# A change to a kernel

A Trainium2 kernel in Tile. Each change is traced through the code before it is run; then its result is given, and at the end why.

## The inputs

From the reference program:

~~~python
D_MODEL = 1024
BATCH = 1
SEQ = 256
DEPTH = 1
MEM_LEN = 256
HEAD_DIM = 64
N_HEADS = D_MODEL // HEAD_DIM
N_KV_GROUPS = 4
HEADS_PER_GROUP = N_HEADS // N_KV_GROUPS
CMP_BLOCK = 32
CMP_STRIDE = 16
SEL_BLOCK = 64
SEL_TOP_N = 16
WINDOW = 512
Q_BLOCK = 128
SEL_Q_CHUNK = 16
CONV_CH = D_MODEL
CONV_WIDTH = 31
X_HEADS = 4
X_HEAD_DIM = D_MODEL // X_HEADS
D_FF = int(math.ceil(8 * D_MODEL / 3 / 256)) * 256
REL_BUCKETS = 32
REL_MAX_DIST = 128
EPS = 1e-6
SPLIT_SIZES = (
    2 * CONV_CH,
    N_HEADS * HEAD_DIM,
    N_KV_GROUPS * HEAD_DIM,
    N_KV_GROUPS * HEAD_DIM,
    N_KV_GROUPS * HEAD_DIM,
    N_KV_GROUPS * HEAD_DIM,
    N_KV_GROUPS * HEAD_DIM,
    N_KV_GROUPS * HEAD_DIM,
    3 * N_HEADS,
    D_MODEL,
    D_MODEL,
)
N_IN = sum(SPLIT_SIZES)
SPLIT_POINTS = tuple(int(v) for v in np.cumsum(SPLIT_SIZES)[:-1])
D_MIX = D_MODEL
D_A = D_MIX // 2
D_B = D_MIX - D_A
A_GROUPS = 8
A_GROUP_DIM = D_A // A_GROUPS
CHUNK = 128
B_HEADS = 8
N_KEYS = 128
def setup_inputs(seed=0):
    out = dict(first_inputs(seed))
    for name, value in second_inputs(seed + 1).items():
        if name != "x":
            out[name + "_2"] = value
    return out
def setup_inputs(seed=0):
    import zlib
    import numpy as np
    out = dict(_drawn_inputs(seed))
    spreads = {}
    factors = {'norm_mix_g': 3.104,
     'conv_ln_g': 2.726,
     'norm_x_g': 6.649,
     'ln_v_g_2': 10.55,
     'ln_v_b_2': 9.861,
     'b_spatial_2': 10.412,
     'out_norm_a_g_2': 10.774,
     'out_norm_b_g_2': 10.305,
     'norm2_g_2': 9.936,
     'final_norm_g_2': 8.178,
     'conv_dw_b': 3.234,
     'conv_ln_b': 4.726,
     'norm_ffn_g': 4.305}
    for name, (base, spread) in spreads.items():
        noise = np.random.default_rng([zlib.crc32(name.encode()), seed]).standard_normal(out[name].shape)
        drawn = base * np.exp(spread * noise) if base else spread * noise
        out[name] = __import__('jax').numpy.asarray(drawn.astype(out[name].dtype))
    for name, factor in factors.items():
        out[name] = (out[name] * factor).astype(out[name].dtype)
    return out
~~~

## The kernel

This version passes the check below. Parts that the changes do not touch are left out, as marked.

~~~python
import math
from collections import deque
from contextlib import ExitStack
import numpy as np
import concourse.bass as bass
import concourse.tile as tile
from concourse import mybir
from concourse._compat import with_exitstack
from concourse.masks import make_identity
F32 = mybir.dt.float32
F32R = mybir.dt.float32r
U32 = mybir.dt.uint32
BF16 = mybir.dt.bfloat16
ACTF = mybir.ActivationFunctionType
# ... lines 15 to 17 left out
P = 128
S = 256
D = 1024
KK = D // P
DFF = 2816
EPS = 1e-6
NEG = -1e30
CW = 31
N_CMP = 15
N_EXP = 16384
CF = 2048
class Stream:
    def __init__(self, nc, raws, pairs, chunks, plain):
        self.nc, self.free, self.pairs, self.chunks, self.plain = nc, list(raws), pairs, chunks, plain
        self.n_loaded = self.n_split = self.n_used = 0
        self.raw, self.parts, self.late = deque(), deque(), []
        self.ahead = len(pairs) - 1
        self.kept = self.retired = None
    def load(self):
        while self.free and self.n_loaded < len(self.chunks):
            src = self.chunks[self.n_loaded][1]
            buf = self.free.pop(0)
            n = src.shape[1]
            self.nc.sync.dma_start(out=buf[:, 0:n], in_=src)
            self.raw.append((buf, n))
            self.n_loaded += 1
    def release(self, buf):
        if buf is self.retired:
            self.retired = None
        else:
            self.free.append(buf)
# ... lines 49 to 54 left out
    def split(self, upto):
        while self.n_split < min(upto, len(self.chunks)):
            self.load()
            buf, n = self.raw.popleft()
            raw = buf[:, 0:n]
            if self.chunks[self.n_split][0] in self.plain:
                self.parts.append(raw)
                self.kept = buf
            else:
                pair = self.pairs.pop(0)
                self.pairs.append(pair)
                hi, lo = (t[:, 0:n] for t in pair)
                self.nc.scalar.copy(out=hi, in_=raw)
                self.nc.vector.tensor_tensor(out=lo, in0=raw, in1=hi.bitcast(F32), op=ALU.subtract)
                self.parts.append((hi, lo))
                self.release(buf)
                self.load()
            self.n_split += 1
    def give_back(self):
        self.release(self.kept)
        self.load()
    def add_pair(self, pair):
        self.pairs.insert(0, pair)
        self.ahead += 1
    def drop_pair(self, pair):
        self.pairs = [p for p in self.pairs if p is not pair]
        self.ahead -= 1
    def flush(self):
        late, self.late = self.late, []
        for f in late:
            f()
    def defer(self, f):
        self.late.append(f)
    def next(self, name, ahead=None):
        assert self.chunks[self.n_used][0] == name, (self.chunks[self.n_used][0], name)
        self.split(self.n_used + 1 + (self.ahead if ahead is None else ahead))
        self.n_used += 1
        self.flush()
        return self.parts.popleft()
def drive(g):
    return next(g, "end") != "end"
@with_exitstack
def tile_model(ctx: ExitStack, tc: tile.TileContext, I: dict, out: bass.AP, dbg=None):
    nc = tc.nc
    V, A, T = nc.vector, nc.scalar, nc.tensor
    ctx.enter_context(tc.manual_schedule())
    bg = deque()
    def run_bg(budget):
        while bg and budget > 0:
            cost, f = bg.popleft()
            f()
            budget -= cost
# ... lines 107 to 112 left out
    const = ctx.enter_context(tc.tile_pool(name="const", bufs=1))
    xnt_p = ctx.enter_context(tc.tile_pool(name="xnt", bufs=1))
    ps_mm = ctx.enter_context(tc.tile_pool(name="ps_mm", bufs=4, space=PSUM))
# ... lines 116 to 118 left out
    def listed(*names):
        for nm in names:
            if isinstance(nm, tuple):
                nm, at = nm
                chunks.append((nm, I[nm][at]))
            elif len(I[nm].shape) == 2:
# ... lines 125 to 135 stand in the diff
    raws = fixed(const, 3, F32, "raw")
    dense = ctx.enter_context(ExitStack())
    par = dense.enter_context(tc.tile_pool(name="par", bufs=1))
    st = Stream(nc, raws, list(zip(his, los)), chunks, ("mem", "cmp_w1"))
    def mm_tile():
        return ps_mm.tile([P, 512], F32, tag="mm", name="mm")
    def tp_tile():
        return ps_tp.tile([P, 512], F32, tag="tp", name="tp")
    ident = const.tile([P, P], F32, name="ident")
    make_identity(nc, ident)
    expo = const.tile([P, 2], F32, name="expo")
    nc.gpsimd.memset(expo, -0.5)
    x_dram = tc.dram_tile([P, 2, D], F32, name="x_dram")
    def split3(hi, lo, src):
        A.copy(out=hi, in_=src)
        V.tensor_tensor(out=lo, in0=src, in1=hi.bitcast(F32), op=ALU.subtract)
# ... lines 152 to 173 left out
    def cols2(name, ah, al, evac, ahead=None):
        w = st.next(name, ahead)
        ps = mm_tile()
        form2(ps[:, 0:S], w, ah, al, 0)
        yield
        form2(ps[:, S:2 * S], w, ah, al, 1)
        st.defer(lambda: evac(ps))
        yield
    def cols1(name, ah, al, evac):
        pp = [mm_tile(), mm_tile()]
        for c in range(2):
            w = st.next(name)
            for tt in range(2):
                form1(pp[tt], w, ah, al, 4 * c, 4, tt, 0, 512, c == 0, c == 1)
                if c == 1:
                    st.defer(lambda tt=tt: evac(tt, pp[tt]))
                yield
# ... lines 191 to 197 stand in the diff
            for tt in range(2):
                for hf in range(2):
                    form1(pp[tt][hf], w, ah, al, 2 * c, 2, tt, hf * 512, 512, c == 0, False)
        c = n_chunks - 2
        w0 = st.next(name)
        w1 = st.next(name, 0)
        for tt in range(2):
            for hf in range(2):
# ... lines 206 to 220 stand in the diff
    def rms_scale(pool, dst, src, width, gain):
        junk = pool.tile([P, D], BF16, tag="junk", bufs=1, name="junk")
        ss = pool.tile([P, 1], F32, tag="ss", name="ss")
        A.activation(out=junk[:, 0:width], in_=src, func=ACTF.Square, accum_out=ss)
        rstd_of(ss, ss, 1.0 / width, 1)
        V.scalar_tensor_tensor(out=dst, in0=src, scalar=ss, in1=gain, op0=ALU.mult, op1=ALU.mult)
    def transpose_split(src, hh, hl, tt, by=None):
        for c in range(0, KK, 4):
            ps = tp_tile()
            for k in range(4):
                o, i = ps[:, k * P:(k + 1) * P], src[:, (c + k) * P:(c + k + 1) * P]
                if by is None:
                    T.transpose(out=o, in_=i, identity=ident)
                else:
                    T.matmul(out=o, lhsT=i, rhs=by, start=True, stop=True)
            pv = ps.rearrange("p (k t) -> p k t", k=4)
            a = hh[:, c:c + 4, tt * P:(tt + 1) * P]
            b = hl[:, c:c + 4, tt * P:(tt + 1) * P]
            A.copy(out=a, in_=pv)
            V.tensor_tensor(out=b, in0=pv, in1=a.bitcast(F32), op=ALU.subtract)
    res = dense.enter_context(tc.tile_pool(name="res", bufs=1))
    ht_p = dense.enter_context(tc.tile_pool(name="ht", bufs=1))
    wk = dense.enter_context(tc.tile_pool(name="wk", bufs=2))
    def x_tile():
# ... lines 245 to 251 stand in the diff
        return t
    def new_ht():
        hh = ht_p.tile([P, KK, S], F32R, tag="hh", name="hh")
# ... lines 255 to 261 stand in the diff
            c = slice(hf * 512, (hf + 1) * 512)
# ... lines 263 to 283 stand in the diff
    cbias = m1.tile([P, 2, 16, 16], F32, name="cbias")
# ... lines 285 to 301 stand in the diff
    brev = []
    for n, tag in enumerate(("cacc", "qT")):
# ... lines 304 to 309 stand in the diff
    for n, nm in enumerate(("conv_dw_b", "conv_ln_g", "conv_ln_b")):
        nc.gpsimd.dma_start(out=cvec[:, n, :], in_=I[nm])
    cm0 = m1.tile([P, 16], F32, name="cm0")
# ... lines 313 to 316 left out
    nc.gpsimd.dma_start(out=cpos, in_=I["cmp_pos"])
    cw2 = m1.tile([64, 2, 64], F32, name="cw2")
    nc.gpsimd.dma_start(out=cw2, in_=I["cmp_w2"])
# ... lines 320 to 357 stand in the diff
    def conv_tap(j, w):
        V.scalar_tensor_tensor(out=cacc[:, j, :], in0=vpad[:, j, w:w + S], scalar=dww[:, j, w:w + 1],
# ... lines 360 to 366 stand in the diff
                for w in range(CW):
                    for i in (j - 1, j):
                        bg.append((0.4, (lambda i=i: conv_first(i)) if w == 0 else (lambda i=i, w=w: conv_tap(i, w))))
# ... lines 370 to 375 stand in the diff
    nsa = res.tile([P, 2, D], F32, tag="x", name="nsa")
    nsah = nsa.rearrange("p t (h d) -> p t h d", h=16)
    zkv = m1.tile([P, 2, 4, S], F32, tag="ynew", name="zkv")
# ... lines 379 to 385 stand in the diff
                nc.gpsimd.dma_start(out=zkv[0:64, n, g, :], in_=src)
                nc.gpsimd.dma_start(out=zkv[64:P, n, g, 0:S - 1], in_=src[:, 1:S])
        return evac
    for n in range(2):
        all_of(cols2("w_c", hh, hl, z_evac(n)), 1.2)
    qT = m1.tile([P, 8, S], F32, tag="qT", name="qT")
# ... lines 392 to 397 stand in the diff
    nc.gpsimd.memset(zs, 0.0)
    cw1 = st.next("cmp_w1").rearrange("p (n l e) -> p n l e", n=2, l=16)
    def compress():
# ... lines 401 to 410 left out
        w2d = m2.tile([P, 4, P], F32, tag="pT", name="w2d")[0:64, 0, :].rearrange("p (a d) -> p a d", a=2)
        V.tensor_copy(out=w2d, in_=bc(cw2[:, 0:1, :], [64, 2, 64]))
        ps = tp_tile()
        T.matmul(out=ps[:, 0:64], lhsT=w2d.rearrange("p a d -> p (a d)"),
                 rhs=zs[:, 0, :, :].rearrange("p g n -> p (g n)"), start=True, stop=True)
        V.tensor_copy(out=kcT.rearrange("p g n -> p (g n)"), in_=ps[:, 0:64])
        for hf in range(2):
            zr = m2.tile([P, 4, P], F32, tag="pT", name="zr")[0:64, 0, :].rearrange("p (h n) -> p h n", h=8)
# ... lines 419 to 421 left out
            T.matmul(out=ps[:, 0:64], lhsT=zr.rearrange("p h n -> p (h n)"), rhs=cw2[:, 1, :], start=True, stop=True)
            V.tensor_tensor(out=vbd[:, hf, :, :], in0=bc(ps[:, 0:64].unsqueeze(1), [P, 8, 64]),
                            in1=bc(bd16.unsqueeze(2), [P, 8, 64]), op=ALU.mult)
# ... lines 425 to 438 stand in the diff
                            in1=cbias[:, tt].rearrange("p (g e r) n -> p g e (r n)", g=2, e=2)[:, :, e], op=ALU.add)
        mx = m2.tile([P, 16], F32, tag="cmx", name="cmx")
        V.tensor_reduce(out=mx, in_=sc, axis=AX.X, op=ALU.max)
        V.tensor_tensor(out=sc, in0=sc, in1=bc(mx.unsqueeze(2), [P, 16, 16]), op=ALU.subtract)
        A.activation(out=sc, in_=sc, func=ACTF.Exp)
# ... lines 444 to 447 left out
        V.tensor_reduce(out=sm, in_=sc, axis=AX.X, op=ALU.add)
        V.tensor_scalar(out=sm, in0=sm, scalar1=1e-30, scalar2=None, op0=ALU.max)
        V.reciprocal(out=sm, in_=sm)
# ... lines 451 to 464 stand in the diff
    vsw = m1.tile([P, 2, 2, S], F32, name="vsw")
    cp = compress()
    for _ in cols1("w_v", hh, hl, lambda tt, ps: A.copy(out=vsw[:, tt, :, :].rearrange("p b n -> p (b n)"), in_=ps)):
# ... lines 468 to 471 left out
    for tt in range(2):
        ps = mm_tile()
# ... lines 474 to 479 left out
        A.activation(out=gate[:, tt, :], in_=ps[:, 0:48], func=ACTF.Sigmoid)
# ... lines 481 to 483 left out
    def attention():
        jobs = [(g, tt, r) for g in range(4) for tt in (1, 0) for r in range(4)]
        state = {}
        def scores(job):
# ... lines 488 to 491 left out
            T.matmul(out=sv, lhsT=qT[po:po + 64, (g // 2) * 4 + r, tt * P:(tt + 1) * P],
                     rhs=ksw[po:po + 64, g // 2, :, 0:n], start=True, stop=True)
            if r == 0:
# ... lines 495 to 501 stand in the diff
                                       op0=ALU.add, op1=ALU.min, accum_out=mx[:, br:br + 1])
                A.activation(out=pr[:, br, 0:n], in_=sn[:, br, 0:n], func=ACTF.Exp, scale=-1.0,
                             bias=mx[:, br:br + 1], accum_out=state["sums"][:, r, br:br + 1])
            return job, pr, state["sums"]
        def transposed(job, pr, sums):
            g, tt, r = job
            nk = tt + 1
            tps = tp_tile()
            for br in range(2):
                for c in range(nk):
                    o = (br * nk + c) * P
                    T.transpose(out=tps[:, o:o + P], in_=pr[:, br, c * P:(c + 1) * P], identity=ident)
            pT = m2.tile([P, 4, P], F32, tag="pT", name="pT").rearrange("p c q -> p (c q)")[:, 0:2 * nk * P]
            A.copy(out=pT, in_=tps[:, 0:2 * nk * P])
            return job, pT.rearrange("p (b c q) -> p b c q", b=2, c=nk), sums
        def values(job, pv, sums):
# ... lines 518 to 526 left out
            if r == 3:
# ... lines 528 to 531 left out
                tmp = m2.tile([P, 4, 2, 64], F32, tag="sn", name="pvs")
                V.tensor_tensor(out=tmp.rearrange("p h b d -> p (h b) d"), in0=acc.rearrange("p h b d -> p (h b) d"),
                                in1=bc(cf.rearrange("p h b -> p (h b)").unsqueeze(2), [P, 8, 64]), op=ALU.mult)
# ... lines 535 to 570 stand in the diff
    sq = m1.tile([P, 4096], F32, tag="bias", name="sq")[:, 0:2048].rearrange("p (j t) -> p j t", j=KK)
    gens = [cols1("w_g", hh, hl, gate_evac(n)) for n in range(2)]
    mps = tp_tile()
    mm3(mps[:, 0:S], [(ones_c, cacc[:, j, :]) for j in range(KK)])
    V.tensor_tensor(out=cacc, in0=cacc, in1=bc(mps[:, 0:S].unsqueeze(1), [P, KK, S]), op=ALU.subtract)
    A.activation(out=sq, in_=cacc, func=ACTF.Square)
    all_of(gens[0])
    vps = tp_tile()
    for tt in range(2):
# ... lines 580 to 591 stand in the diff
    ch = m1.tile([P, KK, S], F32R, tag="vpad", name="ch")
    cl = m1.tile([P, KK, S], F32R, tag="qT", name="cl")
    for j in range(0, KK, 4):
        split3(ch[:, j:j + 4], cl[:, j:j + 4], cacc[:, j:j + 4])
    while drive(gens[1]):
        pass
    def conv_evac(tt, hf, ps):
        c = slice(hf * 512, (hf + 1) * 512)
# ... lines 600 to 607 stand in the diff
    mix.close()
    ext = dense.enter_context(tc.tile_pool(name="ext", bufs=1))
    pair_x = tuple(fixed(ext, 1, F32R, nm)[0] for nm in ("hi_x", "lo_x"))
    st.add_pair(pair_x)
    xat = dense.enter_context(ExitStack())
    xa1 = xat.enter_context(tc.tile_pool(name="xa1", bufs=1))
    xa2 = xat.enter_context(tc.tile_pool(name="xa2", bufs=2))
# ... lines 615 to 621 stand in the diff
    ol_ = xa1.tile([P, KK, S], F32R, name="xol")
    xq = {}
    def x_query(h):
        w = st.next("xq_w")
        ps = tp_tile()
# ... lines 627 to 629 left out
        A.activation(out=t.rearrange("p c t -> p (c t)"), in_=ps, func=ACTF.Copy, scale=1.0 / 16)
# ... lines 631 to 633 left out
        ps = tp_tile()
        sv = ps.rearrange("p (t m) -> p t m", t=2)
        for tt in range(2):
            mm3(sv[:, tt, :], [(q[:, c, tt * P:(tt + 1) * P], xk[:, 2 * h + c, :]) for c in range(2)])
        mx = xa2.tile([P, 2], F32, tag="xmx", name="xmx")
        V.tensor_reduce(out=mx, in_=sv, axis=AX.X, op=ALU.max, negate=True)
        pr = xa2.tile([P, 2, S], F32, tag="xpr", name="xpr")
        sm = xa2.tile([P, 2], F32, tag="xsm", name="xsm")
        for tt in range(2):
            A.activation(out=pr[:, tt, :], in_=sv[:, tt, :], func=ACTF.Exp, bias=mx[:, tt:tt + 1], accum_out=sm[:, tt:tt + 1])
        V.reciprocal(out=sm, in_=sm)
        for tt in range(2):
# ... lines 646 to 648 left out
        tps = tp_tile()
        tv = tps.rearrange("p (c t q) -> p c t q", c=2, t=2)
        for tt in range(2):
            for c in range(2):
                T.transpose(out=tv[:, c, tt, :], in_=pr[:, tt, c * P:(c + 1) * P], identity=ident)
        pT = xa2.tile([P, 2, S], F32, tag="xpT", name="xpT")
        A.copy(out=pT.rearrange("p c q -> p (c q)"), in_=tps)
        return pT
    def x_values(h, pT):
        ops = tp_tile()
# ... lines 659 to 662 left out
    xo = [[mm_tile() for _ in range(2)] for _ in range(2)]
    def x_out(c):
        w = st.next("xo_w")
        for tt in range(2):
# ... lines 667 to 670 left out
    for h in range(4):
        pr = x_scores(h)
# ... lines 673 to 675 left out
            x_out(h - 1)
        pT = x_transposed(pr)
        x_values(h, pT)
# ... lines 679 to 689 stand in the diff
    f1 = ffn.enter_context(tc.tile_pool(name="f1", bufs=1))
    f2 = ffn.enter_context(tc.tile_pool(name="f2", bufs=2))
    fh = f1.tile([P, DFF // P, S], F32R, name="fh")
    fl_ = f1.tile([P, DFF // P, S], F32R, name="fl")
    def ffn_evac(j):
        def evac(ps):
            hid = f2.tile([P, S], F32, tag="hid", name="hid")
            A.activation(out=hid, in_=ps[:, 0:S], func=ACTF.Silu)
            V.tensor_tensor(out=hid, in0=hid, in1=ps[:, S:2 * S], op=ALU.mult)
            split3(fh[:, j, :], fl_[:, j, :], hid)
        return evac
    for j in range(DFF // P):
        all_of(cols2("ffn_in_w", hh, hl, ffn_evac(j)))
    g_f = f1.tile([P, D], F32, name="g_f")
    A.dma_start(out=g_f, in_=I["final_norm_g"].partition_broadcast(P))
# ... lines 705 to 720 stand in the diff
    s1 = b2.enter_context(tc.tile_pool(name="s1", bufs=1))
    s2 = b2.enter_context(tc.tile_pool(name="s2", bufs=2))
    mixo = s1.tile([P, 2, D], F32, name="mixo")
# ... lines 724 to 731 left out
    gv512 = s1.tile([P, 4, 512], F32, name="gv512")
    for n, nm in enumerate(("ln_v_g_2", "ln_v_b_2", "out_norm_a_g_2", "out_norm_b_g_2")):
        nc.gpsimd.dma_start(out=gv512[:, n, :], in_=I[nm].partition_broadcast(P))
    dqT = res.tile([P, 2, 4, S], F32, tag="xk", name="dqT")
# ... lines 736 to 741 stand in the diff
            A.activation(out=src.rearrange("p h a d -> p (h a d)"), in_=ps, func=ACTF.Copy, scale=0.125 if n == 0 else 1.0)
            dst = s2.tile([P, 8, 2, 32], F32, tag="rdst", name="rdst")
            cos = bc(rope[:, tt, 0:1, :], [P, 8, 32])
# ... lines 745 to 765 left out
        for _ in cols1("w_qkv_2", hh, hl, rope_evac(n)):
# ... lines 767 to 770 left out
    for _ in cols1("w_qkv_2", hh, hl, lambda tt, ps: A.copy(out=dv[:, tt, :], in_=ps)):
# ... lines 772 to 776 left out
    def dilated():
        jobs = [(tt, h) for tt in range(2) for h in range(8)]
# ... lines 779 to 794 left out
        def transposed(job, pr, sums):
            tps = tp_tile()
            for c in range(2):
                T.transpose(out=tps[:, c * P:(c + 1) * P], in_=pr[:, c * P:(c + 1) * P], identity=ident)
            pT = s2.tile([P, 2, P], F32, tag="dpT", name="dpT")
            A.copy(out=pT.rearrange("p c q -> p (c q)"), in_=tps[:, 0:256])
            return job, pT, sums
        def values(job, pT, sums):
            tt, h = job
            if h == 0:
                state["pv"] = ps_pv.tile([P, 8, 64], F32, tag="pv", name="pv")
            mm3(state["pv"][:, h, :], [(pT[:, c, :], dv[:, c, h * 64:(h + 1) * 64]) for c in range(2)])
            if h == 7:
                V.reciprocal(out=sums, in_=sums)
                V.tensor_tensor(out=bout[:, tt, :].rearrange("p (h d) -> p h d", h=8), in0=state["pv"],
                                in1=bc(sums.unsqueeze(2), [P, 8, 64]), op=ALU.mult)
                rms_scale(wk, mixo[:, tt, 512:], bout[:, tt, :], 512, gv512[:, 3, :])
        p1 = p2 = None
        for job in jobs + [None, None]:
            p0 = scores(job) if job else None
            q1 = transposed(*p1) if p1 else None
            if p2:
# ... lines 817 to 838 stand in the diff
            pv = ps.rearrange("p (g n d) -> p g n d", g=4, n=2)
            for g in range(4):
                gg = 4 * c + g
                T.matmul(out=pv[:, g, :, :], lhsT=wsT[:, gg, :], rhs=vn[:, :, gg * 64:(gg + 1) * 64], start=True, stop=True)
            for tt in range(2):
# ... lines 844 to 860 stand in the diff
    for tt in range(2):
        transpose_split(mixo[:, tt, :], yh, yl, tt)
    xnh = xnt_p.tile([P, 2, KK, S], F32R, tag="xnt", name="xnt")
# ... lines 864 to 870 stand in the diff
    dense.close()
    peer = ctx.enter_context(tc.tile_pool(name="peer", bufs=1))
    skT = peer.tile([P, 2, P], F32, name="skT")
    A.dma_start(out=skT, in_=I["sub_keys_2"])
    iota_f = peer.tile([P, P], F32, name="iota_f")
    A.dma_start(out=iota_f, in_=I["c_iota"])
# ... lines 877 to 903 left out
        def evac(ps):
            qts[h] = scr2[:, 6144 + (h % 2) * 512:6144 + (h % 2 + 1) * 512]
            A.copy(out=qts[h], in_=ps)
# ... lines 907 to 910 left out
        for tt in range(2):
# ... lines 912 to 914 left out
        def evac():
            A.copy(out=sco[:, :, h, :, :], in_=sps.rearrange("p (t a k) -> p t a k", t=2, a=2))
            to_dbg(f"s{h}", sco[:, :, h, :, :])
            for tt in range(2):
                for a in range(2):
                    topk(v16[:, tt, h, a, :], i16u[:, tt, h, a, :], sco[:, tt, h, a, :], 0.26)
        st.defer(evac)
    for h in range(8):
        for n, _ in enumerate(cols2("w_query_2", xh, xl, query_evac(h))):
# ... lines 924 to 967 left out
        V.tensor_tensor(out=s_[:, 0], in0=bc(iota_f.unsqueeze(1), [P, 4, P]),
                        in1=bc(idxT[:, 0, t0:t0 + 4].unsqueeze(2), [P, 4, P]), op=ALU.is_equal)
# ... lines 970 to 978 left out
        ps = tp_tile()
# ... lines 980 to 985 left out
        V.tensor_tensor(out=o[:, :, 0:there], in0=o[:, :, 0:there], in1=pv[:, :, 0:there], op=ALU.mult)
# ... lines 987 to 989 left out
        def evac():
            pv = ps.rearrange("p (i t) -> p i t", i=2)
            o = act[:, 2 * c:2 * c + 2, :]
            if n_t == 0:
                A.activation(out=o.rearrange("p i t -> p (i t)"), in_=ps, func=ACTF.Gelu_apprx_tanh)
                return
            if n_t < S:
                A.activation(out=o[:, :, n_t:], in_=pv[:, :, n_t:], func=ACTF.Gelu_apprx_tanh)
            A.activation(out=pv[:, :, 0:n_t], in_=pv[:, :, 0:n_t], func=ACTF.Gelu_apprx_tanh)
            V.tensor_tensor(out=o[:, :, 0:n_t], in0=o[:, :, 0:n_t], in1=pv[:, :, 0:n_t], op=ALU.mult)
# ... lines 1000 to 1007 left out
        for b, ps in [(b, weigh_products(b)) for b in todo]:
            weigh_act(b, ps, 2 * c)
        weighed = made
        ps = mm_tile()
# ... lines 1012 to 1045 left out
    wring = xnt_p.tile([P, 4, 2, 2, S], F32R, tag="xnt", name="wring")
    pp = [[mm_tile() for _ in range(2)] for _ in range(2)]
# ... lines 1048 to 1056 left out
        for tt in range(2):
# ... lines 1058 to 1062 left out
    junk = fin[:, 3072:4096]
    ss = fin[:, 4096:4098]
    nc.gpsimd.dma_start(out=x2, in_=x_dram)
    nc.gpsimd.dma_start(out=gf, in_=I["final_norm_g_2"].partition_broadcast(P))
    for tt in range(2):
        for hf in range(2):
            o = x2[:, tt, hf * 512:(hf + 1) * 512]
            V.tensor_tensor(out=o, in0=o, in1=pp[tt][hf], op=ALU.add)
        A.activation(out=junk, in_=x2[:, tt, :], func=ACTF.Square, accum_out=ss[:, tt:tt + 1])
        rstd_of(ss[:, tt:tt + 1], ss[:, tt:tt + 1], 1.0 / D, 1)
        V.scalar_tensor_tensor(out=x2[:, tt, :], in0=x2[:, tt, :], scalar=ss[:, tt:tt + 1], in1=gf, op0=ALU.mult, op1=ALU.mult)
# ... lines 1074 to 1102 left out
        "c_neg": np.tile(np.where(dist < 0, NEG, 0.0).astype(f), (16, 1)),
# ... lines 1104 to 1114 left out
    u, q, kc, vc, ks, vs, kw, vw, gates, g_conv, g_attn = [w[:, s:e] for s, e in zip(cut[:-1], cut[1:])]
# ... lines 1116 to 1160 left out
    for nm in ("norm_mix_g", "norm_x_g", "norm_ffn_g", "norm1_g_2", "norm2_g_2", "ln_v_g_2", "ln_v_b_2",
               "out_norm_a_g_2", "out_norm_b_g_2"):
# ... lines 1163 to 1178 left out
~~~

## The check

Each version is built for the chip and then run in the instruction-level simulator with its race detector on. The run must end, and the outputs must be finite and agree with the reference within bounds. A version can fail by a data race, a semaphore race, a deadlock, NaN or inf, wrong values, a read of memory that it has not written, or a refusal by the build. The simulator fills memory that was never written with NaN and refuses most reads of bytes that still belong to an earlier tile. Tile gives a tile its slot at its first write; tiles of one tag take their slots in the order in which the code first writes them, while other ready work may be reordered; a deadlock over slots is found when the kernel is built.

## Change 1, to the kernel above

~~~diff
--- before.py
+++ after.py
@@ -125,11 +125,11 @@
                 chunks.append((nm, I[nm]))
             else:
                 chunks.extend((nm, I[nm][c]) for c in range(I[nm].shape[0]))
-    listed("mem", ("xkv_k", 0), ("xkv_k", 1), "w_u", "w_k", "w_c", "w_q", "cmp_w1", "w_v", "w_gates",
-           "xkv_v", ("w_g", 4), ("w_g", 5), ("w_g", 6), ("w_g", 7),
-           ("w_g", 0), ("w_g", 1), ("w_g", 2), ("w_g", 3), "conv_pw_w", ("xkv_k", 2), "w_out", ("xkv_k", 3),
-           "xq_w", "xo_w",
-           "ffn_in_w", "ffn_out_w", "w_qkv_2", "w_uv_2", "w_out_2", "w_query_2", "expert_u_2", "expert_v_2")
+    listed("w_u", "w_k", "w_c", "w_q", "mem", "cmp_w1", "w_v", "w_gates",
+           ("xkv_k", 0), ("xkv_k", 1), ("xkv_k", 2), "xkv_v", ("w_g", 4), ("w_g", 5), ("w_g", 6), ("w_g", 7),
+           ("w_g", 0), ("w_g", 1), ("w_g", 2), ("w_g", 3), "conv_pw_w", "w_out", ("xkv_k", 3),
+           "xq_w", "xo_w", "ffn_in_w", "ffn_out_w", ("w_uv_2", 0), ("w_uv_2", 1), "w_qkv_2", ("w_uv_2", 2), ("w_uv_2", 3),
+           "w_out_2", "w_query_2", "expert_u_2", "expert_v_2")
     def fixed(pool, n, dt, name):
         return [pool.tile([P, CF], dt, name=f"{name}{k}") for k in range(n)]
     his, los = fixed(const, 2, F32R, "hi"), fixed(const, 2, F32R, "lo")
@@ -191,7 +191,22 @@
     def all_of(g, budget=0.0):
         for _ in g:
             run_bg(budget)
-    def rows_c(name, n_chunks, ah, al, evac, done=None, mid=None):
+    def finish(pp, evac, root=None, turn=None, mid=None):
+        for tt in range(2):
+            for hf in range(2):
+                evac(tt, hf, pp[tt][hf])
+            if root is not None:
+                root(tt)
+            if tt == 0 and st.ahead < 2:
+                st.split(st.n_used + 1)
+        if mid is not None:
+            mid()
+        if turn is not None:
+            turn(0)
+            turn(1)
+        st.split(st.n_used + st.ahead)
+        st.flush()
+    def rows_c(name, n_chunks, ah, al, **ends):
         pp = [[mm_tile() for _ in range(2)] for _ in range(2)]
         for c in range(n_chunks - 2):
             w = st.next(name)
@@ -206,15 +221,7 @@
                 form1(pp[tt][hf], w0, ah, al, 2 * c, 2, tt, hf * 512, 512, c == 0, False)
             for hf in range(2):
                 form1(pp[tt][hf], w1, ah, al, 2 * c + 2, 2, tt, hf * 512, 512, False, True)
-        for tt in range(2):
-            for hf in range(2):
-                evac(tt, hf, pp[tt][hf])
-            if done is not None:
-                done(tt)
-            if mid is not None and tt == 0:
-                mid()
-        st.split(st.n_used + 1)
-        st.flush()
+        finish(pp, **ends)
     def rstd_of(dst, ss, scale, n):
         V.tensor_scalar(out=dst, in0=ss, scalar1=scale, scalar2=EPS, op0=ALU.mult, op1=ALU.add)
         nc.gpsimd.tensor_tensor(out=dst, in0=dst, in1=bc(expo[:, 0:1], [P, n]), op=ALU.pow)
@@ -245,7 +252,8 @@
         return res.tile([P, 2, D], F32, tag="x", name="x")
     x = x_tile()
     for tt in range(2):
-        A.dma_start(out=x[:, tt, :], in_=I["x"][tt * P:(tt + 1) * P, :])
+        nc.sync.dma_start(out=x[:, tt, :], in_=I["x"][tt * P:(tt + 1) * P, :])
+    st.load()
     def gain_tile(name):
         t = par.tile([P, D], F32, tag="gain", bufs=1, name="gain")
         A.dma_start(out=t, in_=I[name].partition_broadcast(P))
@@ -255,7 +263,7 @@
         hl = ht_p.tile([P, KK, S], F32R, tag="hl", name="hl")
         return hh, hl
     def norm_steps(src, gain, hh, hl, xg):
-        ss = {}
+        ss, dg = {}, {}
         def half(tt, hf):
             if hf == 0:
                 ss[tt] = wk.tile([P, 2], F32, tag="ss2", name="ss2")
@@ -263,21 +271,22 @@
             junk = wk.tile([P, 512], BF16, tag="junk2", name="junk2")
             A.activation(out=junk, in_=src[:, tt, c], func=ACTF.Square, accum_out=ss[tt][:, hf:hf + 1])
             V.tensor_tensor(out=xg[:, tt, c], in0=src[:, tt, c], in1=gain[:, c], op=ALU.mult)
-        def done(tt):
+        def root(tt):
             r = wk.tile([P, 1], F32, tag="rs1", name="rs1")
             V.tensor_scalar(out=r, in0=ss[tt][:, 0:1], scalar1=ss[tt][:, 1:2], scalar2=D * EPS, op0=ALU.add, op1=ALU.add)
             nc.gpsimd.tensor_tensor(out=r, in0=r, in1=expo[:, 0:1], op=ALU.pow)
-            dg = wk.tile([P, P], F32, tag="diag", name="diag")
-            V.tensor_scalar(out=dg, in0=ident, scalar1=r, scalar2=32.0, op0=ALU.mult, op1=ALU.mult)
-            transpose_split(xg[:, tt, :], hh, hl, tt, by=dg)
-        return half, done
+            dg[tt] = wk.tile([P, P], F32, tag="diag", name="diag")
+            V.tensor_scalar(out=dg[tt], in0=ident, scalar1=r, scalar2=32.0, op0=ALU.mult, op1=ALU.mult)
+        def turn(tt):
+            transpose_split(xg[:, tt, :], hh, hl, tt, by=dg[tt])
+        return half, root, turn
     def residual_norm(x, gain, hh, hl, xg):
-        half, done = norm_steps(x, gain, hh, hl, xg)
+        half, root, turn = norm_steps(x, gain, hh, hl, xg)
         def evac(tt, hf, ps):
             o = x[:, tt, hf * 512:(hf + 1) * 512]
             V.tensor_tensor(out=o, in0=o, in1=ps, op=ALU.add)
             half(tt, hf)
-        return evac, done
+        return dict(evac=evac, root=root, turn=turn)
     mix = dense.enter_context(ExitStack())
     m1 = mix.enter_context(tc.tile_pool(name="m1", bufs=1))
     bias = m1.tile([P, 16, S], F32, tag="bias", name="bias")
@@ -285,17 +294,25 @@
     early = ExitStack()
     e1 = early.enter_context(tc.tile_pool(name="e1", bufs=1))
     rb = e1.tile([32, 16], F32, name="rb")
-    nc.gpsimd.dma_start(out=rb, in_=I["rel_bias"])
     oneh = e1.tile([32, 512], F32, name="oneh")
-    nc.gpsimd.dma_start(out=oneh, in_=I["c_bucket"])
     brow = e1.tile([16, 512], F32, name="brow")
-    nc.gpsimd.dma_start(out=brow, in_=I["c_neg"])
     flip = e1.tile([P, P], F32, name="flip")
-    nc.gpsimd.dma_start(out=flip, in_=I["c_flip"])
-    st.split(1)
+    gain = gain_tile("norm_mix_g")
+    for t, nm in ((rb, "rel_bias"), (oneh, "c_bucket"), (brow, "c_neg"), (flip, "c_flip")):
+        A.dma_start(out=t, in_=I[nm])
+    hh, hl = new_ht()
+    xg = m1.tile([P, 2, D], F32, tag="ynew", name="xg")
+    half, root, turn = norm_steps(x, gain, hh, hl, xg)
+    for tt in range(2):
+        half(tt, 0)
+        half(tt, 1)
+        root(tt)
     b_ps = tp_tile()
     T.matmul(out=b_ps[0:16, :], lhsT=rb, rhs=oneh, start=True, stop=True)
     V.tensor_tensor(out=brow, in0=b_ps[0:16, :], in1=brow, op=ALU.add)
+    turn(0)
+    turn(1)
+    st.split(1)
     b_dram = tc.dram_tile([16, 512], F32, name="b_dram")
     nc.gpsimd.dma_start(out=b_dram, in_=brow)
     b_ap = b_dram[:, :]
@@ -304,6 +321,8 @@
         t = m1.tile([P, 8, S], F32, tag=tag, name="brev")
         nc.gpsimd.dma_start(out=t, in_=bass.AP(tensor=b_ap.tensor, offset=b_ap.offset + n * 8 * 512, ap=[[1, P], [512, 8], [1, S]]))
         brev.append(t)
+    vpad = m1.tile([P, KK, CW - 1 + S], F32, tag="vpad", name="vpad")
+    nc.gpsimd.memset(vpad[:, :, 0:CW - 1], 0.0)
     dww = m1.tile([P, KK, CW], F32, name="dww")
     nc.gpsimd.dma_start(out=dww, in_=I["conv_dw_w"])
     cvec = m1.tile([P, 3, KK], F32, name="cvec")
@@ -320,38 +339,12 @@
     ones_c = m1.tile([P, P], F32, name="ones_c")
     nc.gpsimd.memset(ones_c, 1.0 / D)
     nc.gpsimd.memset(cbias, NEG)
-    hh, hl = new_ht()
-    xg = m1.tile([P, 2, D], F32, tag="ynew", name="xg")
-    half, done = norm_steps(x, gain_tile("norm_mix_g"), hh, hl, xg)
-    for tt in range(2):
-        half(tt, 0)
-        half(tt, 1)
-        done(tt)
-    memhl = xnt_p.tile([P, 2, KK, S], F32R, tag="xnt", name="memhl")
-    memh, meml = memhl[:, 0], memhl[:, 1]
-    xk = res.tile([P, 8, S], F32, tag="xk", name="xk")
-    xv = res.tile([P, 2, D], F32, tag="xv", name="xv")
-    split3(memh, meml, st.next("mem", 0).rearrange("p (k t) -> p k t", k=KK))
-    st.give_back()
-    def mem_keys(c, ahead=None):
-        return cols2("xkv_k", memh, meml,
-                     lambda ps: A.copy(out=xk[:, 2 * c:2 * c + 2, :].rearrange("p c t -> p (c t)"), in_=ps), ahead)
-    def mem_values_evac(n):
-        return lambda tt, ps: A.copy(out=xv[:, tt, n * 512:(n + 1) * 512], in_=ps)
-    all_of(mem_keys(0))
-    for n in range(2):
+    def bias_flip(n):
         for c in range(4):
             ps = tp_tile()
             T.matmul(out=ps, lhsT=flip, rhs=brev[n][:, 2 * c:2 * c + 2, :].rearrange("p h k -> p (h k)"), start=True, stop=True)
             A.copy(out=bias[:, 8 * n + 2 * c:8 * n + 2 * c + 2, :].rearrange("p h k -> p (h k)"), in_=ps)
-    nc.gpsimd.tensor_copy(out=cbias[:, 0, :, 0:7], in_=bias[:, :, 159::16])
-    nc.gpsimd.tensor_copy(out=cbias[:, 1, :, 0:15], in_=bias[:, :, 31::16])
-    early.close()
-    m2 = mix.enter_context(tc.tile_pool(name="m2", bufs=2))
-    all_of(mem_keys(1))
-    vpad = m1.tile([P, KK, CW - 1 + S], F32, tag="vpad", name="vpad")
-    nc.gpsimd.memset(vpad[:, :, 0:CW - 1], 0.0)
-    cacc = m1.tile([P, KK, S], F32, tag="cacc", name="cacc")
+    cacc = None
     def conv_first(j):
         V.tensor_scalar(out=cacc[:, j, :], in0=vpad[:, j, 0:S], scalar1=dww[:, j, 0:1],
                         scalar2=cvec[:, 0, j:j + 1], op0=ALU.mult, op1=ALU.add)
@@ -360,7 +353,7 @@
                                in1=cacc[:, j, :], op0=ALU.mult, op1=ALU.add)
     def glu_evac(j):
         def evac(ps):
-            sg = m2.tile([P, 2 * S], F32, tag="sn", name="sg")[:, 0:S]
+            sg = wk.tile([P, S], F32, tag="sg", name="sg")
             A.activation(out=sg, in_=ps[:, S:2 * S], func=ACTF.Sigmoid)
             V.tensor_tensor(out=vpad[:, j, CW - 1:], in0=ps[:, 0:S], in1=sg, op=ALU.mult)
             if j % 2:
@@ -370,6 +363,14 @@
         return evac
     for j in range(KK):
         all_of(cols2("w_u", hh, hl, glu_evac(j)), 1.2)
+        if j == 1:
+            bias_flip(0)
+            bias_flip(1)
+            nc.gpsimd.tensor_copy(out=cbias[:, 0, :, 0:7], in_=bias[:, :, 159::16])
+            nc.gpsimd.tensor_copy(out=cbias[:, 1, :, 0:15], in_=bias[:, :, 31::16])
+            early.close()
+            m2 = mix.enter_context(tc.tile_pool(name="m2", bufs=2))
+            cacc = m1.tile([P, KK, S], F32, tag="cacc", name="cacc")
     ksw = m1.tile([P, 2, 2, S], F32, name="ksw")
     for br in range(2):
         all_of(cols2("w_k", hh, hl, lambda ps, br=br: A.copy(out=ksw[:, :, br, :], in_=ps.rearrange("p (g t) -> p g t", g=2))), 1.2)
@@ -379,7 +380,7 @@
     nc.gpsimd.memset(zkv[64:P, :, :, S - 1:S], 0.0)
     def z_evac(n):
         def evac(ps):
-            kc = m2.tile([P, 2, S], F32, tag="pr", name="kc")
+            kc = m2.tile([P, 2, S], F32, tag="pr", bufs=3, name="kc")
             A.copy(out=kc.rearrange("p g t -> p (g t)"), in_=ps)
             for g in range(4):
                 src = kc[(g % 2) * 64:(g % 2) * 64 + 64, g // 2, :]
@@ -392,6 +393,17 @@
     for c in range(4):
         all_of(cols2("w_q", hh, hl, lambda ps, c=c: A.activation(
             out=qT[:, 2 * c:2 * c + 2, :].rearrange("p c t -> p (c t)"), in_=ps, func=ACTF.Copy, scale=0.125)), 1.2)
+    memhl = xnt_p.tile([P, 2, KK, S], F32R, tag="xnt", name="memhl")
+    memh, meml = memhl[:, 0], memhl[:, 1]
+    xk = res.tile([P, 8, S], F32, tag="xk", name="xk")
+    xv = res.tile([P, 2, D], F32, tag="xv", name="xv")
+    split3(memh, meml, st.next("mem").rearrange("p (k t) -> p k t", k=KK))
+    st.give_back()
+    def mem_keys(c, ahead=None):
+        return cols2("xkv_k", memh, meml,
+                     lambda ps: A.copy(out=xk[:, 2 * c:2 * c + 2, :].rearrange("p c t -> p (c t)"), in_=ps), ahead)
+    def mem_values_evac(n):
+        return lambda tt, ps: A.copy(out=xv[:, tt, n * 512:(n + 1) * 512], in_=ps)
     kcT = m1.tile([P, 4, 16], F32, name="kcT")
     vbd = m1.tile([P, 2, 8, 64], F32, name="vbd")
     zs = m1.tile([64, 2, 4, 16], F32, name="zs")
@@ -425,14 +437,14 @@
         yield
     gate = m1.tile([P, 2, 48], F32, name="gate")
     def cmp_attention(tt):
-        pss = [tp_tile(), tp_tile()]
+        pss = [mm_tile(), mm_tile()]
         for h in range(16):
             g, r = h // 4, h % 4
             po = (g % 2) * 64
             o = ((g // 2) * 4 + r) * 16
             T.matmul(out=pss[g % 2][:, o:o + 16], lhsT=qT[po:po + 64, (g // 2) * 4 + r, tt * P:(tt + 1) * P],
                      rhs=kcT[po:po + 64, g, :], start=True, stop=True)
-        sc = m2.tile([P, 512], F32, tag="sn", name="csc")[:, 0:256].rearrange("p (h n) -> p h n", h=16)
+        sc = m2.tile([P, 16, 16], F32, tag="csc", name="csc")
         for e in range(2):
             V.tensor_tensor(out=sc.rearrange("p (g e r) n -> p g e (r n)", g=2, e=2)[:, :, e],
                             in0=pss[e][:, 0:128].rearrange("p (g m) -> p g m", g=2),
@@ -451,14 +463,14 @@
         V.tensor_tensor(out=sm, in0=sm, in1=gate[:, tt, 0:16], op=ALU.mult)
         V.tensor_tensor(out=sc, in0=sc, in1=bc(sm.unsqueeze(2), [P, 16, 16]), op=ALU.mult)
         yield
-        tps = tp_tile()
+        tps = mm_tile()
         for hf in range(2):
             T.transpose(out=tps[:, hf * P:(hf + 1) * P], in_=sc[:, 8 * hf:8 * hf + 8, :].rearrange("p h n -> p (h n)"), identity=ident)
-        pT = m2.tile([P, 4, P], F32, tag="pT", name="cpT")[:, 0:2, :]
+        pT = m2.tile([P, 2, P], F32, tag="cpT", bufs=1, name="cpT")
         A.copy(out=pT.rearrange("p a q -> p (a q)"), in_=tps[:, 0:256])
         yield
         for hf in range(2):
-            ops = tp_tile()
+            ops = mm_tile()
             T.matmul(out=ops, lhsT=pT[:, hf, :], rhs=vbd[:, hf, :, :].rearrange("p h d -> p (h d)"), start=True, stop=True)
             A.copy(out=nsa[:, tt, 512 * hf:512 * (hf + 1)], in_=ops)
         yield
@@ -495,7 +507,7 @@
                 state["sums"] = m2.tile([P, 4, 2], F32, tag="sums", bufs=3, name="sums")
             sn = m2.tile([P, 2, S], F32, tag="sn", name="sn")
             mx = m2.tile([P, 2], F32, tag="mx", name="mx")
-            pr = m2.tile([P, 2, S], F32, tag="pr", name="pr")
+            pr = m2.tile([P, 2, S], F32, tag="pr", bufs=3, name="pr")
             b = bias[:, 4 * g + r, (1 - tt) * P:S]
             for br in range(2):
                 V.tensor_tensor_reduce(out=sn[:, br, 0:n], in0=sv[:, br, :], in1=b, scale=-1.0, scalar=3e38,
@@ -535,36 +547,39 @@
                 o = nsah[:, tt, 4 * g:4 * g + 4, :]
                 for br in range(2):
                     V.tensor_tensor(out=o, in0=o, in1=tmp[:, :, br, :], op=ALU.add)
-        p1 = p2 = None
-        for job in jobs + [None, None]:
-            p0 = scores(job) if job else None
-            q1 = transposed(*p1) if p1 else None
-            if p2:
-                values(*p2)
-            p1, p2 = p0, q1
+        scored, turned = deque(), deque()
+        for n in range(len(jobs) + 3):
+            if n >= 2 and scored:
+                turned.append(transposed(*scored.popleft()))
+            if n >= 3 and len(turned) > (n < len(jobs) + 2):
+                values(*turned.popleft())
+            if n < len(jobs):
+                scored.append(scores(jobs[n]))
             yield
     ysq = m1.tile([P, 2048], F32, tag="ynew", name="y")
     y = ysq.rearrange("p (t d) -> p t d", t=2)
     def gate_evac(n):
         return lambda tt, ps: A.activation(out=y[:, tt, n * 512:(n + 1) * 512], in_=ps, func=ACTF.Sigmoid)
     def fillers():
+        for c in range(3):
+            yield from mem_keys(c)
         for n in range(2):
             yield from cols1("xkv_v", memh, meml, mem_values_evac(n))
         for n in range(2):
-            yield from cols1("w_g", hh, hl, gate_evac(n))
+            yield from cols1("w_g", hh, hl, lambda tt, ps, n=n: A.copy(out=y[:, tt, n * 512:(n + 1) * 512], in_=ps))
     fl = fillers()
-    for tt in range(2):
-        for _ in cmp_attention(tt):
-            drive(fl)
-            run_bg(1.2)
+    cms = [cmp_attention(0), cmp_attention(1)]
     n = 0
     for _ in attention():
-        if n % 2 == 1:
+        if n % 3 != 2:
             drive(fl)
-        run_bg(1.2)
+        if n < 8:
+            drive(cms[n % 2])
+        run_bg(1.3)
         n += 1
     while drive(fl):
-        run_bg(1.2)
+        run_bg(1.3)
+    A.activation(out=y, in_=y, func=ACTF.Sigmoid)
     st.flush()
     V.tensor_tensor(out=nsa, in0=nsa, in1=y, op=ALU.mult)
     run_bg(1e9)
@@ -580,12 +595,12 @@
         mm3(vps[:, tt:tt + 1], [(sq[:, j, tt * P:(tt + 1) * P], ones_c[:, 0:1]) for j in range(KK)])
     crs = m1.tile([P, 2], F32, name="crs")
     rstd_of(crs, vps[:, 0:2], 1.0, 2)
-    dg = m1.tile([P, 2, P], F32, name="cdiag")
+    dg = m2.tile([P, 2, S], F32, tag="sn", name="cdiag")[:, :, 0:P]
     for tt in range(2):
         V.tensor_scalar(out=dg[:, tt, :], in0=ident, scalar1=crs[:, tt:tt + 1], scalar2=float(D), op0=ALU.mult, op1=ALU.mult)
     drive(gens[1])
     rps = tp_tile()
-    T.matmul(out=rps[:, 0:S], lhsT=ones_c, rhs=dg.rearrange("p t q -> p (t q)"), start=True, stop=True)
+    T.matmul(out=rps[:, 0:S], lhsT=ones_c, rhs=dg, start=True, stop=True)
     V.tensor_tensor(out=cacc, in0=cacc, in1=bc(rps[:, 0:S].unsqueeze(1), [P, KK, S]), op=ALU.mult)
     for j in range(KK):
         A.activation(out=cacc[:, j, :], in_=cacc[:, j, :], func=ACTF.Silu, scale=cvec[:, 1, j:j + 1], bias=cvec[:, 2, j:j + 1])
@@ -600,8 +615,7 @@
         V.tensor_tensor(out=y[:, tt, c], in0=y[:, tt, c], in1=ps, op=ALU.mult)
         V.tensor_tensor(out=y[:, tt, c], in0=y[:, tt, c], in1=nsa[:, tt, c], op=ALU.add)
     yh, yl = new_ht()
-    rows_c("conv_pw_w", 4, ch, cl, conv_evac, done=lambda tt: transpose_split(y[:, tt, :], yh, yl, tt),
-           mid=lambda: all_of(mem_keys(2, 0)))
+    rows_c("conv_pw_w", 4, ch, cl, evac=conv_evac, turn=lambda tt: transpose_split(y[:, tt, :], yh, yl, tt))
     to_dbg("y", y)
     x = x_tile()
     nc.gpsimd.dma_start(out=x, in_=I["x"].rearrange("(t p) d -> p t d", p=P))
@@ -615,7 +629,7 @@
     xg = xa1.tile([P, 2, D], F32, name="xg")
     nh = xa1.tile([P, KK, S], F32R, name="xnh")
     nl = xa1.tile([P, KK, S], F32R, name="xnl")
-    rows_c("w_out", 4, yh, yl, *residual_norm(x, gain_tile("norm_x_g"), nh, nl, xg), mid=lambda: all_of(mem_keys(3, 0)))
+    rows_c("w_out", 4, yh, yl, **residual_norm(x, gain_tile("norm_x_g"), nh, nl, xg), mid=lambda: all_of(mem_keys(3, 0)))
     hh, hl = nh, nl
     to_dbg("x1", x)
     oh_ = xa1.tile([P, KK, S], F32R, name="xoh")
@@ -679,11 +693,7 @@
     x_out(3)
     gain = gain_tile("norm_ffn_g")
     hh, hl = new_ht()
-    evac, done = residual_norm(x, gain, hh, hl, xg)
-    for tt in range(2):
-        for hf in range(2):
-            evac(tt, hf, xo[tt][hf])
-        done(tt)
+    finish(xo, **residual_norm(x, gain, hh, hl, xg))
     to_dbg("x2", x)
     xat.close()
     ffn = dense.enter_context(ExitStack())
@@ -705,16 +715,36 @@
     g_1 = gain_tile("norm1_g_2")
     xg = f1.tile([P, 2, D], F32, name="xg")
     hh, hl = new_ht()
-    half, done = norm_steps(x, g_1, hh, hl, xg)
-    def add_evac(tt, hf, ps):
-        o = x[:, tt, hf * 512:(hf + 1) * 512]
-        V.tensor_tensor(out=o, in0=o, in1=ps, op=ALU.add)
-    def two_norms(tt):
-        rms_scale(wk, x[:, tt, :], x[:, tt, :], D, g_f)
-        for hf in range(2):
-            half(tt, hf)
-        done(tt)
-    rows_c("ffn_out_w", DFF // 256, fh, fl_, add_evac, done=two_norms)
+    xg1 = f1.tile([P, 2, D], F32, name="xg1")
+    ssq, dgs, r1s = {}, {}, {}
+    def evac4(tt, hf, ps):
+        c = slice(hf * 512, (hf + 1) * 512)
+        V.tensor_tensor(out=x[:, tt, c], in0=x[:, tt, c], in1=ps, op=ALU.add)
+        if hf == 0:
+            ssq[tt] = wk.tile([P, 2, 2], F32, tag="ssq", name="ssq")
+        V.tensor_tensor(out=xg1[:, tt, c], in0=x[:, tt, c], in1=g_f[:, c], op=ALU.mult)
+        for k, src in enumerate((x, xg1)):
+            junk = wk.tile([P, 512], BF16, tag="junk2", name="junk2")
+            A.activation(out=junk, in_=src[:, tt, c], func=ACTF.Square, accum_out=ssq[tt][:, k, hf:hf + 1])
+        V.tensor_tensor(out=xg[:, tt, c], in0=xg1[:, tt, c], in1=g_1[:, c], op=ALU.mult)
+    def root4(tt):
+        sq_ = ssq[tt]
+        r1 = wk.tile([P, 1], F32, tag="rs1", name="rs1")
+        r2 = wk.tile([P, 1], F32, tag="rs2", name="rs2")
+        V.tensor_scalar(out=r1, in0=sq_[:, 0, 0:1], scalar1=sq_[:, 0, 1:2], scalar2=1.0 / D, op0=ALU.add, op1=ALU.mult)
+        V.tensor_scalar(out=r1, in0=r1, scalar1=EPS, scalar2=None, op0=ALU.add)
+        nc.gpsimd.tensor_tensor(out=r1, in0=r1, in1=expo[:, 0:1], op=ALU.pow)
+        V.tensor_scalar(out=r2, in0=sq_[:, 1, 0:1], scalar1=sq_[:, 1, 1:2], scalar2=r1, op0=ALU.add, op1=ALU.mult)
+        V.tensor_scalar(out=r2, in0=r2, scalar1=r1, scalar2=1.0 / D, op0=ALU.mult, op1=ALU.mult)
+        V.tensor_scalar(out=r2, in0=r2, scalar1=EPS, scalar2=None, op0=ALU.add)
+        nc.gpsimd.tensor_tensor(out=r2, in0=r2, in1=expo[:, 0:1], op=ALU.pow)
+        dgs[tt] = wk.tile([P, P], F32, tag="diag", name="diag")
+        V.tensor_scalar(out=dgs[tt], in0=ident, scalar1=r1, scalar2=r2, op0=ALU.mult, op1=ALU.mult)
+        r1s[tt] = r1
+    def turn4(tt):
+        transpose_split(xg[:, tt, :], hh, hl, tt, by=dgs[tt])
+        V.tensor_scalar(out=x[:, tt, :], in0=xg1[:, tt, :], scalar1=r1s[tt], scalar2=None, op0=ALU.mult)
+    rows_c("ffn_out_w", DFF // 256, fh, fl_, evac=evac4, root=root4, turn=turn4)
     to_dbg("x4", x)
     ffn.close()
     b2 = dense.enter_context(ExitStack())
@@ -736,6 +766,20 @@
     dv = s1.tile([P, 2, 512], F32, name="dv")
     aout = s1.tile([P, 2, 512], F32, name="aout")
     bout = s1.tile([P, 2, 512], F32, name="bout")
+    ug = s1.tile([P, 2, 512], F32, name="ug")
+    vn = s1.tile([P, 2, 512], F32, name="vn")
+    def v_evac(tt, ps):
+        A.activation(out=vn[:, tt, :], in_=ps, func=ACTF.Gelu_apprx_tanh)
+        stt = s2.tile([P, 6], F32, tag="bst", name="bst")
+        V.bn_stats(out=stt, in_=vn[:, tt, :])
+        mv = s2.tile([P, 2], F32, tag="bmv", name="bmv")
+        V.bn_aggr(out=mv, in_=stt)
+        rs = s2.tile([P, 1], F32, tag="brs", name="brs")
+        rstd_of(rs, mv[:, 1:2], 1.0, 1)
+        V.tensor_scalar(out=vn[:, tt, :], in0=vn[:, tt, :], scalar1=mv[:, 0:1], scalar2=rs, op0=ALU.subtract, op1=ALU.mult)
+        V.tensor_tensor(out=vn[:, tt, :], in0=vn[:, tt, :], in1=gv512[:, 0, :], op=ALU.mult)
+        V.tensor_tensor(out=vn[:, tt, :], in0=vn[:, tt, :], in1=gv512[:, 1, :], op=ALU.add)
+    all_of(cols1("w_uv_2", hh, hl, v_evac))
     def rope_evac(n):
         def evac(tt, ps):
             src = s2.tile([P, 8, 2, 32], F32, tag="rsrc", name="rsrc")
@@ -817,22 +861,8 @@
                 values(*p2)
             p1, p2 = p0, q1
             yield
-    ug = s1.tile([P, 2, 512], F32, name="ug")
-    vn = s1.tile([P, 2, 512], F32, name="vn")
-    def v_evac(tt, ps):
-        A.activation(out=vn[:, tt, :], in_=ps, func=ACTF.Gelu_apprx_tanh)
-        stt = s2.tile([P, 6], F32, tag="bst", name="bst")
-        V.bn_stats(out=stt, in_=vn[:, tt, :])
-        mv = s2.tile([P, 2], F32, tag="bmv", name="bmv")
-        V.bn_aggr(out=mv, in_=stt)
-        rs = s2.tile([P, 1], F32, tag="brs", name="brs")
-        rstd_of(rs, mv[:, 1:2], 1.0, 1)
-        V.tensor_scalar(out=vn[:, tt, :], in0=vn[:, tt, :], scalar1=mv[:, 0:1], scalar2=rs, op0=ALU.subtract, op1=ALU.mult)
-        V.tensor_tensor(out=vn[:, tt, :], in0=vn[:, tt, :], in1=gv512[:, 0, :], op=ALU.mult)
-        V.tensor_tensor(out=vn[:, tt, :], in0=vn[:, tt, :], in1=gv512[:, 1, :], op=ALU.add)
     def gating():
-        yield from cols1("w_uv_2", hh, hl, v_evac)
-        yield from cols1("w_uv_2", hh, hl, lambda tt, ps: A.activation(out=ug[:, tt, :], in_=ps, func=ACTF.Gelu_apprx_tanh))
+        yield from cols1("w_uv_2", hh, hl, lambda tt, ps: A.copy(out=ug[:, tt, :], in_=ps))
         st.flush()
         for c in range(2):
             ps = mm_tile()
@@ -844,17 +874,18 @@
                 o = aout[:, tt, c * 256:(c + 1) * 256].rearrange("p (g d) -> p g d", g=4)
                 V.tensor_tensor(out=o, in0=pv[:, :, tt, :], in1=bc(bsT[:, 4 * c:4 * c + 4].unsqueeze(2), [P, 4, 64]), op=ALU.add)
             yield
-        for tt in range(2):
-            V.tensor_tensor(out=aout[:, tt, :], in0=aout[:, tt, :], in1=ug[:, tt, :], op=ALU.mult)
-            rms_scale(wk, mixo[:, tt, 0:512], aout[:, tt, :], 512, gv512[:, 2, :])
     gt = gating()
     n = 0
     for _ in dilated():
         n += 1
-        if n % 3 != 0 or n < 6:
+        if n % 3 == 2:
             drive(gt)
     while drive(gt):
         pass
+    for tt in range(2):
+        A.activation(out=ug[:, tt, :], in_=ug[:, tt, :], func=ACTF.Gelu_apprx_tanh)
+        V.tensor_tensor(out=aout[:, tt, :], in0=aout[:, tt, :], in1=ug[:, tt, :], op=ALU.mult)
+        rms_scale(wk, mixo[:, tt, 0:512], aout[:, tt, :], 512, gv512[:, 2, :])
     to_dbg("a_out", aout)
     to_dbg("b_out", bout)
     yh, yl = new_ht()
@@ -864,7 +895,7 @@
     xh, xl = xnh[:, 0], xnh[:, 1]
     xg = res.tile([P, 2, D], F32, tag="xv", name="xg")
     st.drop_pair(pair_x)
-    rows_c("w_out_2", 4, yh, yl, *residual_norm(x, gain_tile("norm2_g_2"), xh, xl, xg))
+    rows_c("w_out_2", 4, yh, yl, **residual_norm(x, gain_tile("norm2_g_2"), xh, xl, xg))
     to_dbg("x5", x)
     A.dma_start(out=x_dram, in_=x)
     b2.close()
~~~

### Trace

1. The hunks in order:
   - `listed`: moves "mem" next to "cmp_w1", behind "w_q"; moves `xkv_k` 0–2 and splits up "w_uv_2".
   - `finish`/`rows_c`: splits `done` into `root` and `turn`.
   - x load: moves to the sync queue, followed by `st.load()`.
   - `norm_steps`, `residual_norm`: return three closures or a dict.
   - Setup: normalisation moves before the bias product; `vpad` moves up; the bias flip goes inside the w_u loop; `cacc` and pool m2 open at j == 1.
   - `sg`: moves to wk. `pr` gets bufs=3.
   - "mem" is consumed after w_q by `st.next("mem")`, without the earlier argument 0.
   - `cmp_attention`: takes mm banks and new tags csc, cpT.
   - `attention`: new pipeline; fillers take in `mem_keys(0..2)`.
   - `cdiag`: uses tag sn. Callers of `rows_c` change.
   - ffn_out: fuses two norms (`xg1`, ssq, rs2).
   - uv: order, late Gelu.

2. List order against consumption. w_u is consumed 8 times (`for j in range(KK)`), w_k 2, w_c 2, w_q 4: indices 0–15. Then mem 16, cmp_w1 17, w_v 18 and 19 (`for c in range(2)` in `cols1`), w_gates next, then `xkv_k` 0–2, `xkv_v`, w_g. Consumption in the code is w_u, w_k, w_c, w_q, mem, cmp_w1, w_v, w_gates, then the fillers `mem_keys(0..2)`, xkv_v, w_g. The name assertion in `next` holds at these points.

3. How far does the stream split ahead? `self.ahead = len(pairs) - 1`; `his, los = fixed(const, 2, ...)` gives two pairs, so ahead is 1. The fourth w_q call has n_used = 15 and runs `split(15 + 1 + 1)`, so mem (16) is split there. mem is in the plain tuple `("mem", "cmp_w1")`: `self.parts.append(raw)` and `self.kept = buf`. Call its raw buffer R0, so kept = R0.

4. Now `st.next("mem")`: n_used = 16, argument None, so `split(16 + 1 + 1)` = 18. n_split is 17, so index 17, cmp_w1, is also split. It is plain too: `self.kept = buf` overwrites kept with cmp_w1's buffer, R1. Then `parts.popleft()` returns mem's view of R0, and `split3(memh, meml, ...)` reads the right data. The old call `st.next("mem", 0)` stopped at mem itself, with cmp_w1 far away in the list, so kept was mem's buffer.

5. Which buffer does `st.give_back()` free? It runs `self.release(self.kept)`, that is R1. `release` appends to free unless `buf is self.retired`; `retired` starts as None, and lines 49–54, left out, are the only unseen part of the class. No printed line before this point sets `retired`. So R1 goes to free and `load` runs.

6. Buffer states by hand. Three raws. Each split of an ordinary chunk frees its buffer and loads another, so after w_q 3 (15) is split, 16, 17 and 18 are loaded: R0, R1, R2. Splitting 16 and 17 frees nothing; the raw deque is then [18 in R2]. `give_back` frees R1 and `load` issues `nc.sync.dma_start(out=buf[:, 0:n], in_=src)` for index 19, w_v's second chunk, into R1. A w_v chunk serves `form1` with 4 k-blocks of 512 columns, 2048 columns, so it would cover the whole of cmp_w1.

7. Is cmp_w1 read before that DMA? `cw1 = st.next("cmp_w1").rearrange(...)` comes later and only takes the view of R1 out of `parts`. `compress` is a generator made after it (`cp = compress()`) and first driven in the w_v loop. Its readers of cw1 lie in lines left out, but `zs`, the target, is only zeroed after `give_back`, so they follow the DMA in the program. Tile orders by access history on the same tile: the DMA into R1 is a write before those reads. The read is therefore ordered, and it gets a later weight's data, not cmp_w1.

8. It then worsens. `next("cmp_w1")` splits 18 and loads 20 into R2; the first w_v `next` splits 19 from R1, frees R1, and loads 21 into R1. Whatever cw1 reads after that is a later weight. R0 is never given back by a printed line. If the unseen part of `compress` calls `give_back` again, kept is still R1 and it is freed twice. Two buffers still circulate, so `raw.popleft()` does not run dry.

9. What kind of failure? R1 is one fixed tile of pool const, fully written, so no unwritten bytes and no other tile's bytes. w_v and xkv_k are finite weights. zs becomes a wrong hidden state, `kcT` and `vbd` are wrong; the scores have their row maximum subtracted before Exp and the sum is clamped by `op0=ALU.max` with 1e-30, so the results stay finite. `A.copy(out=nsa...)` places them in nsa, which reaches the output. Wrong finite values follow.

10. Could another fault come sooner? `cacc` is None until j == 1 ends; conv jobs are queued by the evac of j = 1, which `st.defer` holds until the j = 2 `next`, after the assignment. `brev` (tags cacc, qT) is read by `bias_flip` before cacc's first write. The tag "ynew" passes from `xg` to `zkv` only after the transposes. These close on those lines.

11. Could the mm ring of four deadlock in `cmp_attention`? For n < 8 the fillers are driven at n = 0, 1, 3, 4, 6, 7: six yields, exactly three `mem_keys`, one bank live at a time. Each half of `cmp_attention` takes at most two. Three of four are live, so no cycle is visible.

12. `rows_c` and `finish`: four banks are evacuated before `mid` asks for a bank, since the evac loop stands above `mid()`. In w_out, `st.ahead` is 2 after `add_pair`, so the inner split is skipped. `xo` takes the same path.

13. The fused norm: r1 is the first reciprocal root, `sum(xg1²)·r1²/D + EPS` feeds r2, and the diagonal is r1·r2; x is rewritten as xg1·r1. All operands of `root4` sit in SBUF, Pool touches no PSUM. It is consistent. The `xg1` tile adds 8 KiB in f1; the total cannot be formed from the printed lines.

14. Weighing: the overwritten cmp_w1 buffer is certain on every schedule, because it is set by Python bookkeeping. A space refusal is only possible. The forecast is finite but wrong outputs, arising in the compressed attention branch.

Verdict before the run: it gives wrong values (chance of passing: 4 in 100).

### Result

The version deadlocked.

~~~text
DeadlockException: Deadlock detected!
Tile cpT_1734 (needed by I-1735, InstTensorCopy from kernel.py::470) is waiting for a slot of tag 'cpT' (without tag= or offset=, a tile's tag is its name) of pool 'm2' (bufs=1); all of that tag's slots are held by cpT_1705.
Tile mm_1797 (needed by I-1798, InstMatmult from kernel.py::474) is waiting for a slot of tag 'mm' (without tag= or offset=, a tile's tag is its name) of pool 'ps_mm' (bufs=4); all of that tag's slots are held by mm_1622, mm_1731, mm_1769, mm_1794.
If the tiles on a line above must be live at the same time, raise bufs= for their tag or give some of them another tag.
  line 1206, in kernel: with tile.TileContext(nc) as tc:
~~~

## Trying a fix

cpT_1734's copy, I-1735, waits for the single slot of cpT_1705. `drive(cms[n % 2])` writes cpT_1705 at n = 4 and cpT_1734 at n = 5, but reads cpT_1705 at n = 6. ScalarE's evacuations of mm_1622, mm_1769 and mm_1794 queue behind I-1735, which itself must empty mm_1731, so mm_1797 finds no bank. Finishing generator 1 before generator 0 is better than a second slot: `values` adds job 3 into `nsa[:, 1]` at n = 6, before generator 1 writes it at n = 7. Two further slips: cmp_w1's split replaces `kept` before `give_back` (step 5), and the new Sigmoid over `y` precedes the `st.flush()` that issues the last w_g copies. The former needs argument 0, the latter a swap.

~~~diff
--- before.py
+++ after.py
@@ -398,5 +398,5 @@
     xk = res.tile([P, 8, S], F32, tag="xk", name="xk")
     xv = res.tile([P, 2, D], F32, tag="xv", name="xv")
-    split3(memh, meml, st.next("mem").rearrange("p (k t) -> p k t", k=KK))
+    split3(memh, meml, st.next("mem", 0).rearrange("p (k t) -> p k t", k=KK))
     st.give_back()
     def mem_keys(c, ahead=None):
@@ -575,11 +575,11 @@
             drive(fl)
         if n < 8:
-            drive(cms[n % 2])
+            drive(cms[1 - n // 4])
         run_bg(1.3)
         n += 1
     while drive(fl):
         run_bg(1.3)
+    st.flush()
     A.activation(out=y, in_=y, func=ACTF.Sigmoid)
-    st.flush()
     V.tensor_tensor(out=nsa, in0=nsa, in1=y, op=ALU.mult)
     run_bg(1e9)
~~~

Generator 1 fills `nsa[:, 1]` at n = 3 and generator 0 fills `nsa[:, 0]` at n = 7, before the first sums at n = 6 and n = 10. One cpT slot then suffices, and no more than three mm banks are needed together. `kept` is mem's buffer at `give_back`, and Sigmoid reads a complete `y`. No tile grows. The remaining risk is a fault hidden later, in left-out buffer handling, the ffn norm or the space total; a pass is likelier than not. Chance of passing: 77 in 100.

The patched version passed the check.

The pass confirms that the three edits together clear the deadlock and the check's other tests. It does not prove any edit alone, and the patched version was not run on a chip. The counts of n for the two generators assume a fourth yield in the lines left out of `cmp_attention`, which the cause does not say, and the count of three mm banks assumes that the lines left out of `scores` draw none from `ps_mm`. The patch cures the fault. It gives up the alternation of the two generators and the early split of cmp_w1.

## Why change 1 failed

The rule: when all of a tag's slots are held, its next tile waits for a slot until an earlier holder's last use. A copy written before the other generator's value matmuls is not a deadlock by itself, because it may wait for them. Here it closed a cycle: the second of those matmuls needed an mm bank, and every bank could be emptied only by ScalarE at that copy or behind it. Before the change, `for _ in cmp_attention(tt)` ran each generator to its end, ahead of `attention`, and the tile was drawn from the two-slot tag pT.

On a chip. The build stops while the instructions are being ordered, so no program exists and nothing reaches a chip.

The trace in hindsight. Step 11 went wrong at "one bank live at a time" and at "Three of four are live, so no cycle is visible". It counted one generator plus a filler, though `cms[n % 2]` keeps two open, and it ignored that a filler's evacuation is deferred past the next copy. Step 1 names the tag cpT, but no step looked at its `bufs=1`.

Steps 3 to 9, on `self.kept = buf` being overwritten, hold by the printed lines as far as which buffer is freed. The patched version avoids that with argument 0; the fault could only show after a build, and no run tested it alone.

Two further places went unvisited. `A.activation(out=y, in_=y, func=ACTF.Sigmoid)` stood before `st.flush()`, so columns 512 to 1023 of y would be read before they are written, and step 14's forecast of finite outputs did not hold either. The order of the tt = 1 copies into nsa and the additions of `values` was not traced at all. The deadlock stopped the build before either could show.

To carry over. When generators driven in turn share a tag that has fewer slots than they hold between them, write out the order of each copy into that tag and the reads that release it. Count the PSUM slots held by every open generator and every deferred evacuation queued behind that copy.
